# A change to a kernel

A Trainium2 kernel in raw Bass. Each change is traced through the code before it is run; then its result is given, and at the end why.

## The inputs

From the reference program:

~~~python
D_MODEL = 1024
BATCH = 1
SEQ = 256
DEPTH = 1
D_RNN = D_MODEL
N_RNN_BLOCKS = 8
RNN_BLOCK = D_RNN // N_RNN_BLOCKS
RNN_CONV_W = 4
LRU_C = 8.0
D_CONF = D_MODEL
CONF_CONV_W = 31
N_GROUPS = 4
EXPERTS_PER_GROUP = 8
N_EXPERTS = N_GROUPS * EXPERTS_PER_GROUP
TOP_K_IN_GROUP = 2
D_EXPERT = 256
RMS_EPS = 1e-6
LN_EPS = 1e-5
SPLITS = (D_RNN, 2 * D_RNN, 2 * D_RNN + D_CONF, 2 * D_RNN + 2 * D_CONF,
          2 * D_RNN + 2 * D_CONF + D_MODEL)
D_IN_PROJ = 2 * D_RNN + 2 * D_CONF + 2 * D_MODEL
kernel_name = "hawk_conformer_hmoe_block"
_drawn_inputs = setup_inputs
def setup_inputs(seed: int = 0) -> dict:
    key = jax.random.key(seed)
    ks = jax.random.split(key, 24)
    f32 = jnp.float32
    L = DEPTH
    def nrm(k, shape, scale):
        return jax.random.normal(k, shape, f32) * scale
    a0 = jax.random.uniform(ks[6], (L, D_RNN), f32, 0.9, 0.999)
    return {
        "x": jax.random.normal(ks[0], (BATCH, SEQ, D_MODEL), f32),
        "g_mix": 1.0 + nrm(ks[1], (L, D_MODEL), 0.01),
        "w_in": nrm(ks[2], (L, D_MODEL, D_IN_PROJ), D_MODEL ** -0.5),
        "rnn_conv_w": nrm(ks[3], (L, RNN_CONV_W, D_RNN), RNN_CONV_W ** -0.5),
        "rnn_conv_b": nrm(ks[4], (L, D_RNN), 0.01),
        "lru_w_r": nrm(ks[5], (L, N_RNN_BLOCKS, RNN_BLOCK, RNN_BLOCK), RNN_BLOCK ** -0.5),
        "lru_b_r": nrm(ks[7], (L, N_RNN_BLOCKS, RNN_BLOCK), 0.01),
        "lru_w_i": nrm(ks[8], (L, N_RNN_BLOCKS, RNN_BLOCK, RNN_BLOCK), RNN_BLOCK ** -0.5),
        "lru_b_i": nrm(ks[9], (L, N_RNN_BLOCKS, RNN_BLOCK), 0.01),
        "lru_a_param": jnp.log(a0) - jnp.log1p(-a0),
        "w_rnn_out": nrm(ks[10], (L, D_RNN, D_MODEL), D_RNN ** -0.5),
        "conf_conv_w": nrm(ks[11], (L, CONF_CONV_W, D_CONF), CONF_CONV_W ** -0.5),
        "conf_conv_b": nrm(ks[12], (L, D_CONF), 0.01),
        "conf_ln_g": 1.0 + nrm(ks[13], (L, D_CONF), 0.01),
        "conf_ln_b": nrm(ks[14], (L, D_CONF), 0.01),
        "w_conf_out": nrm(ks[15], (L, D_CONF, D_MODEL), D_CONF ** -0.5),
        "w_out": nrm(ks[16], (L, D_MODEL, D_MODEL), D_MODEL ** -0.5),
        "g_ffn": 1.0 + nrm(ks[17], (L, D_MODEL), 0.01),
        "w_group_router": nrm(ks[18], (L, D_MODEL, N_GROUPS), D_MODEL ** -0.5),
        "b_group_router": nrm(ks[19], (L, N_GROUPS), 0.01),
        "w_expert_router": nrm(ks[20], (L, D_MODEL, N_EXPERTS), D_MODEL ** -0.5),
        "b_expert_router": nrm(ks[21], (L, N_EXPERTS), 0.01),
        "w_gate": nrm(ks[22], (L, N_EXPERTS, D_MODEL, D_EXPERT), D_MODEL ** -0.5),
        "w_up": nrm(ks[23], (L, N_EXPERTS, D_MODEL, D_EXPERT), D_MODEL ** -0.5),
        "w_down": nrm(jax.random.fold_in(key, 99), (L, N_EXPERTS, D_EXPERT, D_MODEL), D_EXPERT ** -0.5),
        "g_final": 1.0 + nrm(jax.random.fold_in(key, 100), (D_MODEL,), 0.01),
    }
def setup_inputs(seed=0):
    import zlib
    import numpy as np
    out = dict(_drawn_inputs(seed))
    spreads = {}
    factors = {'g_mix': 12.03,
     'rnn_conv_b': 8.801,
     'lru_b_r': 36.98,
     'lru_b_i': 29.551,
     'conf_ln_g': 200.0,
     'conf_ln_b': 200.0,
     'b_group_router': 21.568,
     'b_expert_router': 64.0,
     'g_final': 181.31,
     'conf_conv_b': 8.0,
     'g_ffn': 8.0}
    for name, (base, spread) in spreads.items():
        noise = np.random.default_rng([zlib.crc32(name.encode()), seed]).standard_normal(out[name].shape)
        drawn = base * np.exp(spread * noise) if base else spread * noise
        out[name] = __import__('jax').numpy.asarray(drawn.astype(out[name].dtype))
    for name, factor in factors.items():
        out[name] = (out[name] * factor).astype(out[name].dtype)
    return out
~~~

## The kernel

This version passes the check below. Parts that the changes do not touch are left out, as marked.

~~~python
from contextlib import ExitStack
import concourse.bass as bass
from concourse import mybir
F32 = mybir.dt.float32
F32R = mybir.dt.float32r
BF16 = mybir.dt.bfloat16
I32 = mybir.dt.int32
ALU = mybir.AluOpType
ACT = mybir.ActivationFunctionType
ENG = mybir.EngineType
AX = mybir.AxisListType.X
P = 128
T = 256
TC = T // P
D = 1024
KC = D // P
CONVW = 31
RNNW = 4
LRU_C = 8.0
RMS_EPS = 1e-6
LN_EPS = 1e-5
NG = 4
NE = 32
PER_GROUP = NE // NG
FE = 256
FC = FE // P
SLOTS = 64
QUAD = 4
NQ = NE // QUAD
PANEL = 2048
PN = PANEL // KC
SEG = D // PN
NMIX = 9 * SEG
UNITS = 6
RING = 8
SPAN = 4
SPAN_UNITS = SPAN * UNITS
EXTRA = 20
LOW = 6
K_RNN, K_GELU, K_GA, K_GB, K_YA, K_YB, K_WOUT = (n * SEG for n in range(2, 9))
SPLIT = [1, 2, 3] + list(range(K_GA, NMIX))
HI_SLOT, MIX_SLOT = SEG, 2 * SEG
R_GMIX, R_RCB, R_RCW, R_BR, R_BI, R_A, R_CCB, R_LNG, R_LNB, R_GFFN, R_CCW = 0, 1, 2, 6, 7, 8, 9, 10, 11, 12, 13
NROW = R_CCW + CONVW
def bcast(ap, axis, n):
    shape = list(ap.shape)
    shape[axis] = n
    return ap.broadcast_to(shape)
def build(nc, x, g_mix, w_in, rnn_conv_w, rnn_conv_b, lru_w_r, lru_b_r, lru_w_i, lru_b_i, lru_a_param,
# ... lines 50 to 54 left out
    def sb(name, shape, dt=F32, where=None):
        return (where or stack).enter_context(nc.sbuf_tensor(name, shape, dt))
    def loop(engine, lo, hi):
        return nc.Fori(lo, hi, engines=(engine,), hint_back_edge=True)
    def sem(name):
        return stack.enter_context(nc.semaphore(name))
    with stack:
# ... lines 62 to 65 left out
            hres = sb("hres", [P, TC, D], F32, alias)
            actT = sb("actT", [P, KC, T], F32, alias)
        extra = sb("extra", [P, 2, PANEL])
        par = sb("par", [P, KC, NROW])
        ident = sb("ident", [P, P])
        ones = sb("ones", [P, P])
# ... lines 72 to 75 left out
        stat = sb("stat", [P, 20])
# ... lines 77 to 84 left out
        u_hi = sb("u_hi", [P, KC, T], F32R, mixer_mem)
        u_lo = sb("u_lo", [P, KC, T], F32R, mixer_mem)
        MIXER = [("bufG", 0), ("cpad", CONVW - 1), ("bufC", 0), ("bufA", RNNW - 1), ("gateA", 0),
# ... lines 88 to 91 left out
        bufG_r, cpad_r, bufC_r, bufA_r, gateA_r, _, _, _ = (
            sb(name + "_r", [P, KC, T + pad], F32R, mixer_mem) for name, pad in MIXER)
        vecs = bufB[0:NROW, 0:4, :].rearrange("p a b -> p (a b)")
        rdiag = bufD[:, 0, :].rearrange("p (t a) -> p t a", t=TC)
        lruw = gateB[:, :, :].rearrange("p (w a) (h j) -> p w (a h) j", w=2, h=2)
        lsc = sb("lsc", [P, 8, KC], F32, mixer_mem)
        cacc = sb("cacc", [P, 2, T], F32, mixer_mem)
        lnw = sb("lnw", [P, 3, T], F32, mixer_mem)
# ... lines 100 to 122 left out
        ps = stack.enter_context(nc.psum_tensor("ps", [P, 8, 512], F32))
        x_in = [sem(f"x_in{tc}") for tc in range(TC)]
        vec_in = sem("vec_in")
# ... lines 126 to 133 left out
        gp_step = sem("gp_step")
        dve_step = sem("dve_step")
        act_step = sem("act_step")
        dve_rdiag = sem("dve_rdiag")
        pe_rstd = sem("pe_rstd")
        dve_rstd = sem("dve_rstd")
        dve_u = sem("dve_u")
        pe_par = sem("pe_par")
        par_ready = sem("par_ready")
        act_ssq = sem("act_ssq")
        dve_var = sem("dve_var")
        act_std = sem("act_std")
        act_whi = sem("act_whi")
        dve_wlo = sem("dve_wlo")
        act_split = sem("act_split")
        dve_split = sem("dve_split")
# ... lines 150 to 154 left out
        pe_chunk = sem("pe_chunk")
        act_evac = sem("act_evac")
# ... lines 157 to 212 left out
        def rows_by_chunk(w):
            return w.rearrange("(k p) n -> p k n", p=P)
        win_v = rows_by_chunk(w_in[0])
        tail_v = [rows_by_chunk(w[0]) for w in (w_rnn_out, w_conf_out, w_out)]
        SEG_RNN, SEG_GELU, SEG_CVAL, SEG_CGATE, SEG_GA, SEG_GB = range(6)
        C_HALVES = (slice(0, KC // 2), slice(KC // 2, KC))
        def unit(u):
            return ring[:, 2 * u:2 * u + 2, :] if u < LOW else ring_high[:, 2 * (u - LOW):2 * (u - LOW) + 2, :]
        def slot_kn(t, s):
            return t[:, s, :].rearrange("p (k n) -> p k n", k=KC)
        param_rows = [(R_GMIX, g_mix), (R_CCW, conf_conv_w[0]), (R_RCW, rnn_conv_w[0]), (R_RCB, rnn_conv_b),
                      (R_CCB, conf_conv_b), (R_GFFN, g_ffn),
                      (R_BR, lru_b_r.rearrange("l h j -> l (h j)")),
                      (R_BI, lru_b_i.rearrange("l h j -> l (h j)")), (R_A, lru_a_param),
                      (R_LNG, conf_ln_g), (R_LNB, conf_ln_b)]
        block = stack.enter_context(nc.Block())
        @block.sync
        def _(sp):
            for tc in range(TC):
                sp.dma_start(hres[:, tc, :], x_v[:, tc, :]).then_inc(x_in[tc], 16)
            for r, v in param_rows[:5]:
                sp.dma_start(vecs[r:r + v.shape[0], :], v).then_inc(vec_in, 16)
            def load_unit(g, n):
                pair, part = n % UNITS // 3, n % 3
                dst, full = (extra[:, :, :], extra_full) if n == EXTRA else (unit(n % RING), ex_full[n % RING])
                for j in range(2):
                    e = g % NQ * QUAD + (2 * pair + j)
                    for h in range(2):
                        if part < 2:
                            src = (w_gate, w_up)[h][0, bass.ds(e, 1), :, :].rearrange("a (k p) n -> p (a k) n", p=P)
                            src = src[:, part * KC // 2:(part + 1) * KC // 2, :]
                            d = dst.rearrange("p a (k n) -> p (a k) n", n=4 * FE)[:, :, (2 * j + h) * FE:(2 * j + h + 1) * FE]
                        else:
                            src = w_down[0, bass.ds(e, 1), :, :].rearrange("a (f p) n -> p (a f) n", p=P)[:, h, :]
                            d = dst[:, j, h * D:(h + 1) * D]
                        sp.dma_start(d, src).then_inc(full, 16)
            def place_free(first, n):
                if n % SPAN_UNITS == (EXTRA + RING) % SPAN_UNITS:
                    return
                before = n - (SPAN_UNITS if n == EXTRA else RING)
                g, pair, part = first + before // UNITS, before % UNITS // 3, before % 3
                if part < 2:
                    sp.wait_ge((pe_gu_half, pe_gu)[part], g * 2 + (pair + 1))
                else:
                    sp.wait_ge(pe_down, g * 2 + (pair + 2))
            order = [(seg, p) for p in range(SEG) for seg in (SEG_CVAL, SEG_CGATE)]
            order += [(seg, p) for seg in (SEG_RNN, SEG_GELU, SEG_GA, SEG_GB, 6, 7, 8) for p in range(SEG)]
            for k in range(NMIX):
                if k >= SEG:
                    sp.wait_ge(pe_chunk, KC + 2 * (k - SEG + 1))
                seg, p = order[k]
                if seg < 6:
                    src = win_v[:, :, seg * D + p * PN: seg * D + (p + 1) * PN]
                else:
                    src = tail_v[seg - 6][:, :, p * PN:(p + 1) * PN]
                sp.dma_start(slot_kn(ring, MIX_SLOT + k % SEG), src).then_inc(mixw_full[k % SEG], 16)
                if k in (K_RNN, K_RNN + SEG // 2):
                    load_unit(0, (k - K_RNN) // 2)
                if k == K_YB + 1:
                    load_unit(LOW // UNITS, LOW)
            sp.wait_ge(pe_chunk, KC + 8 * KC)
            sp.wait_ge(dve_yb, 1)
            sp.dma_start(gffn[:, :], bcast(g_ffn, 0, P)).then_inc(gains_in, 16)
            sp.dma_start(gfin[:, :], bcast(g_final.rearrange("(a d) -> a d", a=1), 0, P)).then_inc(gains_in, 16)
            load_unit((LOW + 1) // UNITS, LOW + 1)
            for p in (1, 3):
                sp.wait_ge(pe_wout, 2 * (p + 1))
                for s in (HI_SLOT + p, MIX_SLOT + p):
                    load_unit(0, s // 2)
            sp.wait_ge(pe_h_in, 1)
            load_unit(EXTRA // UNITS, EXTRA)
            sp.wait_ge(dve_rankT, 1)
            for q in range(NQ):
                sp.dma_start(rank_q[:, q, :], rankT[q * QUAD:(q + 1) * QUAD, :]).then_inc(rankq_in, 16)
            for n in range(RING, SPAN_UNITS):
                if n != EXTRA:
# ... lines 289 to 303 left out
        def _(gp):
            n = [0]
            def link(ins):
                n[0] += 1
                ins.then_inc(gp_step, 1)
                gp.wait_ge(gp_step, n[0])
            link(gp.memset(ident[:, :], 0.0))
            link(gp.memset(ones[:, :], 1.0))
            link(gp.affine_select(out=ident[:, :], in_=ident[:, :], compare_op=ALU.not_equal, fill=1.0, base=0,
                                  pattern=[[-1, P]], channel_multiplier=1))
            link(gp.memset(ones_b[:, :], 1.0))
            link(gp.affine_select(out=tri_b[:, :], in_=ones_b[:, :], compare_op=ALU.is_gt, fill=0.0, base=0,
                                  pattern=[[1, P]], channel_multiplier=-1))
            link(gp.memset(bufA[:, :, 0:RNNW - 1], 0.0))
            link(gp.memset(cpad[:, :, 0:CONVW - 1], 0.0))
            link(gp.iota(iota_s[:, :], pattern=[[1, SLOTS]], base=1, channel_multiplier=0,
                         allow_small_or_imprecise_dtypes=True))
            link(gp.iota(desc[:, :], pattern=[[-1, NE]], base=NE, channel_multiplier=0,
                         allow_small_or_imprecise_dtypes=True))
            for half in (slice(0, SLOTS), slice(SLOTS, P)):
                link(gp.iota(slot_no[half, :], pattern=[[0, 1]], base=1, channel_multiplier=1,
                             allow_small_or_imprecise_dtypes=True))
            link(gp.tensor_scalar(selT[:, :, :].rearrange("p a (b t) -> p (a b) t", b=TC),
                                  bcast(ones[:, :].rearrange("p (a t) -> p a t", a=1), 1, 2 * TC),
                                  0.0, None, ALU.mult))
            gp.memset(wslot[:, :], 0.0).then_inc(dve_ws, 1)
            gp.wait_ge(dve_ws, 1)
            link(gp.memset(pair_row[:, :, :], 0.0))
            link(gp.affine_select(out=pair_row[:, :, :].rearrange("q a (b s) -> q (a b) s", b=2),
                                  in_=pair_row[:, :, :].rearrange("q a (b s) -> q (a b) s", b=2),
                                  compare_op=ALU.not_equal, fill=1.0, base=0,
                                  pattern=[[-1, QUAD], [0, SLOTS]], channel_multiplier=1))
            gp.wait_ge(mixw_full[SEG - 1], 16)
            gp.dma_start(lruw[:, 0, :, :], lru_w_r[0].rearrange("h i j -> i h j")).then_inc(lruw_in, 16)
            gp.dma_start(lruw[:, 1, :, :], lru_w_i[0].rearrange("h i j -> i h j")).then_inc(lruw_in, 16)
            gp.dma_start(wrt[:, :, 0:NG], rows_by_chunk(w_group_router[0])).then_inc(router_in, 16)
            gp.dma_start(wrt[:, :, NG:], rows_by_chunk(w_expert_router[0])).then_inc(router_in, 16)
            gp.dma_start(brt[:, 0:NG], bcast(b_group_router, 0, P)).then_inc(router_in, 16)
            gp.dma_start(brt[:, NG:], bcast(b_expert_router, 0, P)).then_inc(router_in, 16)
        @block.scalar
        def _(act):
            for r, v in param_rows[5:]:
                act.dma_start(vecs[r:r + v.shape[0], :], v).then_inc(vec_in, 16)
            def ready(func, n):
                act.activation(stat[:, 16 + n:17 + n], ones[:, 0:1], func)
            act.wait_ge(gp_step, 2)
            ready(ACT.Sqrt, 0)
            for tc in range(TC):
                act.wait_ge(x_in[tc], 16)
                act.activation(gateA[:, 4 * tc:4 * tc + 4, :].rearrange("p a b -> p (a b)"), hres[:, tc, :], ACT.Square,
                               accum_out=stat[:, tc:tc + 1]).then_inc(act_ssq, 1)
            act.wait_ge(dve_var, 1)
            act.activation(stat[:, 4:6], stat[:, 2:4], ACT.Sqrt).then_inc(act_std, 1)
            act.wait_ge(pe_chunk, KC)
            act.wait_ge(par_ready, 1)
            for c in range(KC):
                act.activation(actT[:, c, :], ps[:, c % 4, c // 4 * T:(c // 4 + 1) * T], ACT.Copy,
                               scale=par[:, c, R_GMIX:R_GMIX + 1]).then_inc(act_evac, 1)
            def take_conformer(i):
                for b in range(4):
                    act.wait_ge(pe_chunk, i * 4 + (KC + b + 1))
                    c = bass.ds(i * 2 + b % 2, 1)
                    d = cpad[:, c, CONVW - 1:] if b < 2 else gateA[:, c, :]
                    act.activation(d.rearrange("p a b -> p (a b)"), ps[:, b, 0:T],
                                   ACT.Copy if b < 2 else ACT.Sigmoid).then_inc(act_evac, 1)
            def weight_hi(k):
                act.wait_ge(mixw_full[k % SEG], 16 * (k // SEG + 1))
                act.activation(ring_r[:, HI_SLOT + k % SEG, :], ring[:, MIX_SLOT + k % SEG, :], ACT.Copy
                               ).then_inc(act_whi, 1)
            def take_panel(k, func, dst, before=None):
                for m in (2 * k, 2 * k + 1):
                    c = m % KC
                    act.wait_ge(pe_chunk, KC + m + 1)
                    if before:
                        before(c)
                    act.activation(dst[:, c, 0:T], ps[:, m % 4, 0:T], func).then_inc(act_evac, 1)
            def take_ga(p):
                take_panel(K_GA + p, ACT.Sigmoid, gateA, before=lambda c: act.wait_ge(dve_cmul, c + 1))
            def take_gb(p):
                take_panel(K_GB + p, ACT.Sigmoid, gateB)
            def take_ya(p):
                take_panel(K_YA + p, ACT.Copy, bufD)
            act.wait_ge(dve_u, KC)
            act.activation(u_hi[:, :, :], actT[:, :, :], ACT.Copy).then_inc(act_split, 1)
            for k in SPLIT[:3]:
                weight_hi(k)
            act.wait_ge(dve_labs, 1)
            act.activation(lsc[:, 1, :], lsc[:, 0, :], ACT.Exp, scale=-1.0).then_inc(act_lexp, 1)
            ready(ACT.Sigmoid, 3)
            def first_taps(i):
                act.wait_ge(dve_cmul, i * 2 + 2)
                for c in (2 * i, 2 * i + 1):
                    act.activation(bufC[:, c, :], cpad[:, c, 0:T], ACT.Identity, scale=par[:, c, R_CCW:R_CCW + 1],
                                   bias=par[:, c, R_CCB:R_CCB + 1]).then_inc(act_ctap, 1)
            def take_rnn(i):
                for b in range(4):
                    c = i * 4 + b
                    act.wait_ge(pe_chunk, 3 * KC + c + 1)
                    act.activation(bufA[:, c, RNNW - 1:], ps[:, b, 0:T], ACT.Copy).then_inc(act_evac, 1)
                    act.wait_ge(act_evac, 3 * KC + c + 1)
                    act.activation(bufB[:, c, :], bufA[:, c, 0:T], ACT.Identity, scale=par[:, c, R_RCW:R_RCW + 1],
                                   bias=par[:, c, R_RCB:R_RCB + 1]).then_inc(act_tap, 1)
            act.wait_ge(gp_step, 7)
            take_conformer(0)
            first_taps(0)
# ... lines 409 to 477 left out
            for p in range(SEG):
                weight_hi(K_YB + 2 + p)
                for c in (2 * p, 2 * p + 1):
                    act.wait_ge(dve_yb, 2 * c + 2)
                    act.activation(bufA_r[:, c, 0:T], gateA[:, c, :], ACT.Copy).then_inc(act_split, 1)
            weight_hi(K_WOUT + 2)
            weight_hi(K_WOUT + 3)
            def squares(p):
                for tc in range(TC):
                    act.wait_ge(dve_h, 2 * p + tc + 1)
                    act.activation(gateB[:, 2 * p + tc, :], hres[:, tc, p * PN:(p + 1) * PN], ACT.Square,
                                   accum_out=ssp[:, tc, p:p + 1]).then_inc(act_ssq, 1)
            def take_hT(p):
                for c in (2 * p, 2 * p + 1):
                    act.wait_ge(pe_hT, c + 1)
                    act.activation(actT[:, c, :], ps[:, c % 2, 0:T], ACT.Copy).then_inc(act_hT, 1)
            ready(ACT.Sqrt, 1)
            for p in range(SEG):
                squares(p)
                if p:
                    take_hT(p - 1)
            act.wait_ge(dve_var, 2)
            act.activation(stat[:, 4:6], stat[:, 2:4], ACT.Sqrt).then_inc(act_std, 1)
            take_hT(SEG - 1)
            act.wait_ge(dve_rstd2, 1)
# ... lines 503 to 513 left out
            def weighted_hi(pair, downs, weights):
                act.wait_ge(pe_down, downs)
                act.wait_ge(dve_ws, weights)
                act.activation(y_hi[:, :], ps[:, 6:8, :].rearrange("p a b -> p (a b)"), ACT.Copy,
                               scale=wslot[:, pair:pair + 1]).then_inc(act_yhi, 1)
            act.wait_ge(dve_rankT, 1)
            with loop(ENG.Activation, 0, n_rounds * NQ) as g:
# ... lines 521 to 542 left out
            for tc in range(TC):
# ... lines 544 to 546 left out
                act.wait_ge(dve_fin, 2 * tc + 1)
                act.activation(stat[:, 4 + tc:5 + tc], stat[:, 2 + tc:3 + tc], ACT.Sqrt).then_inc(act_fstd, 1)
        @block.vector
        def _(v):
            n = [0]
            def step(ins):
                n[0] += 1
                ins.then_inc(dve_step, 1)
                return n[0]
            def link(ins):
                v.wait_ge(dve_step, step(ins))
            def weight_lo(k):
                v.wait_ge(act_whi, SPLIT.index(k) + 1)
                v.tensor_tensor(ring_r[:, MIX_SLOT + k % SEG, :], ring[:, MIX_SLOT + k % SEG, :],
                                ring_r[:, HI_SLOT + k % SEG, :].bitcast(F32), ALU.subtract).then_inc(dve_wlo, 1)
            def operand_lo(count, lo, full, hi):
                v.wait_ge(act_split, count)
                v.tensor_tensor(lo, full, hi.bitcast(F32), ALU.subtract).then_inc(dve_split, 1)
            v.wait_ge(act_ssq, TC)
            v.tensor_scalar(stat[:, 2:4], stat[:, 0:2], 1.0 / D, RMS_EPS, ALU.mult, ALU.add
                            ).then_inc(dve_var, 1)
            v.wait_ge(pe_par, 1)
            v.tensor_copy(par[:, :, :].rearrange("p k r -> p (k r)"), ps[:, 7, 0:KC * NROW]).then_inc(par_ready, 1)
            v.wait_ge(act_std, 1)
            link(v.reciprocal(stat[:, 6:8], stat[:, 4:6]))
            v.wait_ge(gp_step, 3)
            for tc in range(TC):
                v.tensor_scalar(rdiag[:, tc, :], ident[:, :], stat[:, 6 + tc:7 + tc], None, ALU.mult
                                ).then_inc(dve_rdiag, 1)
            v.wait_ge(pe_rstd, 1)
            v.tensor_copy(lnw[:, 2, :], ps[:, 6, 0:T]).then_inc(dve_rstd, 1)
            v.wait_ge(dve_rstd, 1)
            for c in range(KC):
                v.wait_ge(act_evac, c + 1)
                v.tensor_tensor(actT[:, c, :], actT[:, c, :], lnw[:, 2, :], ALU.mult).then_inc(dve_u, 1)
            v.wait_ge(par_ready, 1)
            a_par = par[:, :, R_A:R_A + 1].rearrange("p k r -> p (k r)")
            link(v.tensor_scalar(lsc[:, 2, :], a_par, -1.0, None, ALU.mult))
            v.tensor_tensor(lsc[:, 0, :], lsc[:, 2, :], a_par, ALU.max).then_inc(dve_labs, 1)
            v.wait_ge(dve_u, KC)
            operand_lo(1, u_lo[:, :, :], actT[:, :, :], u_hi[:, :, :])
            for k in SPLIT[:3]:
                weight_lo(k)
            v.wait_ge(act_lexp, 1)
# ... lines 591 to 601 left out
            v.scalar_tensor_tensor(out=lsc[:, 7, :], in0=lsc[:, 6, :], scalar=-2.0 * LRU_C,
                                   in1=lsc[:, 3, :], op0=ALU.mult, op1=ALU.add).then_inc(dve_lsc, 1)
            def conv(lo, hi, src, acc, dst, taps, w_row, b_row, before, done, between={}, first=0, start=None):
                per = 2 * (taps - 1 - first)
                base = n[0] - lo * per
# ... lines 607 to 626 left out
            def gated(i):
                v.wait_ge(act_evac, i * 4 + (KC + 4))
                for j in range(2):
                    cc = bass.ds(i * 2 + j, 1)
                    c = cpad[:, cc, CONVW - 1:].rearrange("p a b -> p (a b)")
                    v.tensor_tensor(c, c, gateA[:, cc, :].rearrange("p a b -> p (a b)"), ALU.mult
                                    ).then_inc(dve_cmul, 1)
            def conformer_conv(lo, hi, before, **how):
                conv(lo, hi, cpad, lambda c, j: cacc[:, j:j + 1, :], lambda c, j: cpad[:, c, CONVW - 1:],
                     CONVW, R_CCW, R_CCB, before, dve_conv, **how)
# ... lines 637 to 641 left out
            def tap_and_sums(i):
                v.wait_ge(act_ctap, i * 2 + 2)
                v.wait_ge(dve_conv, i * 2)
# ... lines 645 to 649 left out
            def input_and_sums(i):
                v.wait_ge(dve_cmul, KC)
                v.wait_ge(dve_conv, KC - 2)
# ... lines 653 to 702 left out
            for p in range(SEG):
                for tc in range(TC):
                    v.wait_ge(pe_wout, 2 * p + tc + 1)
                    hcol = hres[:, tc, p * PN:(p + 1) * PN]
                    v.tensor_tensor(hcol, hcol, ps[:, 4 + tc, 0:PN], ALU.add).then_inc(dve_h, 1)
                if p == 0:
                    weight_lo(K_WOUT + 3)
# ... lines 710 to 715 left out
                for tc in range(TC):
                    v.wait_ge(dve_h, 2 * p + tc + 1)
                    cols = slice(p * PN, (p + 1) * PN)
                    v.tensor_tensor(hg[:, tc, cols], hres[:, tc, cols], gffn[:, cols], ALU.mult).then_inc(dve_hg, 1)
            v.wait_ge(act_ssq, TC + 2 * SEG)
            link(v.tensor_reduce(stat[:, 0:2], ssp[:, :, :], AX, ALU.add))
            v.tensor_scalar(stat[:, 2:4], stat[:, 0:2], 1.0 / D, RMS_EPS, ALU.mult, ALU.add).then_inc(dve_var, 1)
            v.wait_ge(act_std, 2)
            v.reciprocal(stat[:, 6:8], stat[:, 4:6]).then_inc(dve_rstd2, 1)
            v.wait_ge(dve_rstd2, 1)
            def hn_low(tc, half):
                cols = slice(half * D // 2, (half + 1) * D // 2)
                v.wait_ge(act_hn, tc + 1)
                v.scalar_tensor_tensor(out=hn_lo[:, tc, cols], in0=hg[:, tc, cols], scalar=stat[:, 6 + tc:7 + tc],
                                       in1=hn_hi[:, tc, cols].bitcast(F32), op0=ALU.mult, op1=ALU.subtract
                                       ).then_inc(dve_hn, 1)
            def col(k):
                return stat[:, k:k + TC].rearrange("p (t a) -> p t a", a=1)
# ... lines 734 to 741 left out
            def first_of(dst, src, top, width, tmp):
                link(v.tensor_tensor(rt[:, tmp, :, 0:width], src, bcast(top, 2, width), ALU.is_equal))
                d = bcast(desc[:, 0:width].rearrange("p (a w) -> p a w", a=1), 1, TC)
                link(v.tensor_tensor(rt[:, tmp, :, 0:width], rt[:, tmp, :, 0:width], d, ALU.mult))
                link(v.tensor_reduce(stat[:, 14:16], rt[:, tmp, :, 0:width], AX, ALU.max))
                link(v.tensor_tensor(dst, rt[:, tmp, :, 0:width], bcast(col(14), 2, width), ALU.is_equal))
# ... lines 748 to 774 left out
            def fill_sel(q):
                for tc in range(TC):
                    ins = v.tensor_tensor(
                        sel[:, tc, :].rearrange("p (e s) -> p e s", s=SLOTS),
                        bcast(rank[:, tc, q].rearrange("p (e a) -> p e a", a=1), 2, SLOTS),
                        bcast(iota_s[:, :].rearrange("p (a s) -> p a s", a=1), 1, QUAD), ALU.is_equal)
                return ins
# ... lines 782 to 813 left out
            def weighted_lo(pair, yhis):
                v.wait_ge(act_yhi, yhis)
                v.scalar_tensor_tensor(out=y_lo[:, :], in0=ps[:, 6:8, :].rearrange("p a b -> p (a b)"),
                                       scalar=wslot[:, pair:pair + 1], in1=y_hi[:, :].bitcast(F32),
                                       op0=ALU.mult, op1=ALU.subtract).then_inc(dve_ylo, 1)
# ... lines 819 to 850 left out
            for tc in range(TC):
# ... lines 852 to 854 left out
                v.wait_ge(act_fstd, tc + 1)
                v.reciprocal(stat[:, 6 + tc:7 + tc], stat[:, 4 + tc:5 + tc]).then_inc(dve_fin, 1)
                v.wait_ge(dve_fin, 2 * tc + 2)
                for half in range(2):
# ... lines 859 to 861 left out
                                           op0=ALU.mult, op1=ALU.mult).then_inc(dve_out, 1)
        @block.tensor
        def _(pe):
            def keep_warm(n):
                for _ in range(n):
                    pe.matmul(ps[:, 5, 0:P], ones[:, :], ones[:, :], start=True, stop=True)
            pe.wait_ge(gp_step, 3)
            keep_warm(7)
            for tc in range(TC):
                pe.wait_ge(x_in[tc], 16)
                for c in range(KC):
                    last = pe.transpose(ps[:, c % 4, c // 4 * T + tc * P:c // 4 * T + (tc + 1) * P],
                                        hres[:, tc, c * P:(c + 1) * P], ident[:, :])
            last.then_inc(pe_chunk, KC)
            pe.wait_ge(vec_in, 16 * 11)
            for c in range(KC):
                last = pe.transpose(ps[:, 7, c * NROW:(c + 1) * NROW], vecs[:, c * P:(c + 1) * P],
                                    ident[0:NROW, 0:NROW])
            last.then_inc(pe_par, 1)
            keep_warm(6)
            for tc in range(TC):
                pe.wait_ge(dve_rdiag, tc + 1)
                last = pe.matmul(ps[:, 6, tc * P:(tc + 1) * P], ones[:, :], rdiag[:, tc, :], start=True, stop=True)
            last.then_inc(pe_rstd, 1)
            keep_warm(7)
            def whole_panel(s, p, first=False):
                pe.wait_ge(mixw_full[p], s * 16 + 16)
                w = slot_kn(ring, MIX_SLOT + p)
                for m in (2 * p, 2 * p + 1):
                    pe.wait_ge(act_evac, s * KC + max(KC + m - 3, KC))
                    for k in range(KC):
                        if first:
                            pe.wait_ge(dve_u, k + 1)
                        last = pe.matmul(ps[:, m % 4, 0:T], w[:, k, (m % 2) * P:(m % 2 + 1) * P],
                                         actT[:, k, :], start=(k == 0), stop=(k == KC - 1))
                    last.then_inc(pe_chunk, 1)
            def split_products(dst, w_hi, w_lo, x_hi, x_lo, before=None):
                for k in range(KC):
                    if before:
                        before(k)
                    pe.matmul(dst, w_hi(k), x_hi(k), start=(k == 0), stop=False)
                    pe.matmul(dst, w_hi(k), x_lo(k), start=False, stop=False)
                    last = pe.matmul(dst, w_lo(k), x_hi(k), start=False, stop=(k == KC - 1))
                return last
            def split_panel(k, x_hi, x_lo, before):
                pe.wait_ge(dve_wlo, SPLIT.index(k) + 1)
                w_hi, w_lo = slot_kn(ring_r, HI_SLOT + k % SEG), slot_kn(ring_r, MIX_SLOT + k % SEG)
                for m in (2 * k, 2 * k + 1):
                    before(m)
                    cols = slice((m % 2) * P, (m % 2 + 1) * P)
                    split_products(ps[:, m % 4, 0:T], lambda c: w_hi[:, c, cols], lambda c: w_lo[:, c, cols],
                                   lambda c: x_hi[:, c, 0:T], lambda c: x_lo[:, c, 0:T]).then_inc(pe_chunk, 1)
            def evac_bank(m):
                pe.wait_ge(act_evac, KC + max(m - 3, 0))
            whole_panel(0, 0, first=True)
            pe.wait_ge(dve_split, 1)
            for k in SPLIT[:3]:
                split_panel(k, u_hi, u_lo, evac_bank)
            with loop(ENG.PE, 1, K_GA // SEG) as s:
                for p in range(SEG):
                    whole_panel(s, p)
            def recurrence_gates():
                pe.wait_ge(lruw_in, 32)
                for m in range(2 * KC):
                    c, w = m // 2, m % 2
                    if w == 0:
                        pe.wait_ge(dve_conv4, c + 1)
                    if m >= 4:
                        pe.wait_ge(act_lru, m - 3)
                    pe.matmul(ps[:, 4 + m % 4, 0:T], lruw[:, w, c, :], bufB[:, c, :], start=True, stop=True
                              ).then_inc(pe_lru, 1)
            def channel_sums(src, bank):
                for c in range(KC):
                    last = pe.matmul(ps[:, bank, 0:T], ones[:, :], src[:, c, :], start=(c == 0), stop=(c == KC - 1))
                last.then_inc(pe_sum, 1)
# ... lines 937 to 943 left out
                if k == K_YA - 1:
                    pe.wait_ge(act_sq, 1)
                    channel_sums(bufB, 5)
            pe.wait_ge(dve_split, 2)
            for k in range(K_YA, K_YB):
                split_panel(k, bufA_r, bufG_r, evac_bank)
            pe.wait_ge(dve_split, 4)
            def yb_bank(m):
                m -= 2 * K_YB
                if m < 4:
                    pe.wait_ge(act_evac, 8 * KC + m - 3)
                else:
                    pe.wait_ge(dve_yb, 2 * (m - 3) - 1)
            for k in range(K_YB, K_WOUT):
                split_panel(k, cpad_r, bufC_r, yb_bank)
            def h_transposes(p):
                for c in (2 * p, 2 * p + 1):
                    if c >= 2:
                        pe.wait_ge(act_hT, c - 1)
                    for tc in range(TC):
                        pe.wait_ge(dve_h, 2 * p + tc + 1)
                        last = pe.transpose(ps[:, c % 2, tc * P:(tc + 1) * P], hres[:, tc, c * P:(c + 1) * P],
                                            ident[:, :])
                    last.then_inc(pe_hT, 1)
            def logits(p):
                for c in (2 * p, 2 * p + 1):
                    pe.wait_ge(act_hT, c + 1)
                    for tc in range(TC):
                        last = pe.matmul(ps[:, 2 + tc, 0:NG + NE], actT[:, c, tc * P:(tc + 1) * P], wrt[:, c, :],
                                         start=(c == 0), stop=(c == KC - 1))
                return last
            for p in range(SEG):
                pe.wait_ge(dve_wlo, SPLIT.index(K_WOUT + p) + 1)
                w_hi, w_lo = slot_kn(ring_r, HI_SLOT + p), slot_kn(ring_r, MIX_SLOT + p)
                for tc in range(TC):
                    if p:
                        pe.wait_ge(dve_h, 2 * (p - 1) + tc + 1)
                    tok = slice(tc * P, (tc + 1) * P)
                    split_products(ps[:, 4 + tc, 0:PN], lambda k: bufA_r[:, k, tok], lambda k: gateA_r[:, k, tok],
                                   lambda k: w_hi[:, k, :], lambda k: w_lo[:, k, :],
                                   before=(lambda k: pe.wait_ge(dve_split, 4 + k + 1)) if p == tc == 0 else None
                                   ).then_inc(pe_wout, 1)
                if p >= 1:
                    h_transposes(p - 1)
# ... lines 988 to 993 left out
            logits(SEG - 1).then_inc(pe_logit, 1)
            pe.wait_ge(gp_step, 14)
            for b in (6, 7):
                last = pe.matmul(ps[:, b, :], selT[:, 0, 0:P], selT[:, :, :].rearrange("p a t -> p (a t)"),
# ... lines 998 to 1020 left out
            def scatter(pair, y, halves=(0, 1), stop=False):
                for nn in halves:
                    for tc in range(TC):
                        last = pe.matmul(ps[:, 2 * tc + nn, :], selT[:, pair, tc * P:(tc + 1) * P],
                                         y[:, nn * 512:(nn + 1) * 512], start=False, stop=stop,
                                         skip_group_check=True)
                last.then_inc(pe_scat, 1)
# ... lines 1028 to 1033 left out
                def wait_unit(n):
                    n += u * UNITS
                    if n == EXTRA:
                        pe.wait_ge(extra_full, i * 64 + 64)
                        return extra
                    loads = SPAN_UNITS // RING - (n % RING == EXTRA % RING)
                    pe.wait_ge(ex_full[n % RING], i * (64 * loads) + 64 * (n // RING + 1))
                    return unit(n % RING)
# ... lines 1042 to 1112 left out
_INS = ["x", "g_mix", "w_in", "rnn_conv_w", "rnn_conv_b", "lru_w_r", "lru_b_r", "lru_w_i", "lru_b_i",
# ... lines 1114 to 1116 left out
def kernel(**inputs):
# ... lines 1118 to 1122 left out
    for name in _INS:
        a = np.ascontiguousarray(inputs[name])
        arrays[f"in_{name}"] = a
        args.append(nc.dram_tensor(f"in_{name}", a.shape, mybir.dt.from_np(a.dtype), kind="ExternalInput").ap())
    shape = inputs["x"].shape
    out = nc.dram_tensor("out", shape, F32, kind="ExternalOutput").ap()
# ... lines 1129 to 1132 left out
~~~

## The check

Each version is built for the chip and then run in the instruction-level simulator with its race detector on. The run must end, and the outputs must be finite and agree with the reference within bounds. A version can fail by a data race, a semaphore race, a deadlock, NaN or inf, wrong values, a read of memory that it has not written, or a refusal by the build. The simulator fills memory that was never written with NaN and refuses most reads of bytes that still belong to an earlier tile.

## Change 1, to the kernel above

~~~diff
--- before.py
+++ after.py
@@ -92,7 +92,8 @@
         bufG_r, cpad_r, bufC_r, bufA_r, gateA_r, _, _, _ = (
             sb(name + "_r", [P, KC, T + pad], F32R, mixer_mem) for name, pad in MIXER)
         vecs = bufB[0:NROW, 0:4, :].rearrange("p a b -> p (a b)")
-        rdiag = bufD[:, 0, :].rearrange("p (t a) -> p t a", t=TC)
+        gmix = bufD[:, 0:4, :].rearrange("p a b -> p (a b)")
+        u_tok = bufC[:, :, :].rearrange("p (t a) b -> p t (a b)", t=TC)
         lruw = gateB[:, :, :].rearrange("p (w a) (h j) -> p w (a h) j", w=2, h=2)
         lsc = sb("lsc", [P, 8, KC], F32, mixer_mem)
         cacc = sb("cacc", [P, 2, T], F32, mixer_mem)
@@ -134,10 +135,12 @@
         gp_step = sem("gp_step")
         dve_step = sem("dve_step")
         act_step = sem("act_step")
-        dve_rdiag = sem("dve_rdiag")
-        pe_rstd = sem("pe_rstd")
+        gmix_in = sem("gmix_in")
         dve_rstd = sem("dve_rstd")
-        dve_u = sem("dve_u")
+        dve_utok = sem("dve_utok")
+        pe_uT = sem("pe_uT")
+        act_uT = sem("act_uT")
+        dve_uT = sem("dve_uT")
         pe_par = sem("pe_par")
         par_ready = sem("par_ready")
         act_ssq = sem("act_ssq")
@@ -216,6 +219,8 @@
         tail_v = [rows_by_chunk(w[0]) for w in (w_rnn_out, w_conf_out, w_out)]
         SEG_RNN, SEG_GELU, SEG_CVAL, SEG_CGATE, SEG_GA, SEG_GB = range(6)
         C_HALVES = (slice(0, KC // 2), slice(KC // 2, KC))
+        def uT_pair(t, b):
+            return t[:, 2 * b:2 * b + 2, :].rearrange("p a b -> p (a b)")
         def unit(u):
             return ring[:, 2 * u:2 * u + 2, :] if u < LOW else ring_high[:, 2 * (u - LOW):2 * (u - LOW) + 2, :]
         def slot_kn(t, s):
@@ -230,8 +235,6 @@
         def _(sp):
             for tc in range(TC):
                 sp.dma_start(hres[:, tc, :], x_v[:, tc, :]).then_inc(x_in[tc], 16)
-            for r, v in param_rows[:5]:
-                sp.dma_start(vecs[r:r + v.shape[0], :], v).then_inc(vec_in, 16)
             def load_unit(g, n):
                 pair, part = n % UNITS // 3, n % 3
                 dst, full = (extra[:, :, :], extra_full) if n == EXTRA else (unit(n % RING), ex_full[n % RING])
@@ -266,6 +269,9 @@
                 else:
                     src = tail_v[seg - 6][:, :, p * PN:(p + 1) * PN]
                 sp.dma_start(slot_kn(ring, MIX_SLOT + k % SEG), src).then_inc(mixw_full[k % SEG], 16)
+                if k == 0:
+                    for r, v in param_rows[:5]:
+                        sp.dma_start(vecs[r:r + v.shape[0], :], v).then_inc(vec_in, 16)
                 if k in (K_RNN, K_RNN + SEG // 2):
                     load_unit(0, (k - K_RNN) // 2)
                 if k == K_YB + 1:
@@ -342,6 +348,7 @@
             gp.dma_start(brt[:, NG:], bcast(b_expert_router, 0, P)).then_inc(router_in, 16)
         @block.scalar
         def _(act):
+            act.dma_start(gmix, bcast(g_mix, 0, P)).then_inc(gmix_in, 16)
             for r, v in param_rows[5:]:
                 act.dma_start(vecs[r:r + v.shape[0], :], v).then_inc(vec_in, 16)
             def ready(func, n):
@@ -352,13 +359,14 @@
                 act.wait_ge(x_in[tc], 16)
                 act.activation(gateA[:, 4 * tc:4 * tc + 4, :].rearrange("p a b -> p (a b)"), hres[:, tc, :], ACT.Square,
                                accum_out=stat[:, tc:tc + 1]).then_inc(act_ssq, 1)
-            act.wait_ge(dve_var, 1)
-            act.activation(stat[:, 4:6], stat[:, 2:4], ACT.Sqrt).then_inc(act_std, 1)
-            act.wait_ge(pe_chunk, KC)
-            act.wait_ge(par_ready, 1)
-            for c in range(KC):
-                act.activation(actT[:, c, :], ps[:, c % 4, c // 4 * T:(c // 4 + 1) * T], ACT.Copy,
-                               scale=par[:, c, R_GMIX:R_GMIX + 1]).then_inc(act_evac, 1)
+                act.wait_ge(dve_var, tc + 1)
+                act.activation(stat[:, 4 + tc:5 + tc], stat[:, 2 + tc:3 + tc], ACT.Sqrt).then_inc(act_std, 1)
+            for b in range(2):
+                act.wait_ge(pe_uT, b + 1)
+                act.activation(uT_pair(actT, b), ps[:, 4 + b, :], ACT.Copy).then_inc(act_uT, 1)
+            for b in range(4):
+                act.wait_ge(pe_uT, b + 1)
+                act.activation(uT_pair(u_hi, b), ps[:, 4 + b, :], ACT.Copy).then_inc(act_evac, 2)
             def take_conformer(i):
                 for b in range(4):
                     act.wait_ge(pe_chunk, i * 4 + (KC + b + 1))
@@ -383,8 +391,6 @@
                 take_panel(K_GB + p, ACT.Sigmoid, gateB)
             def take_ya(p):
                 take_panel(K_YA + p, ACT.Copy, bufD)
-            act.wait_ge(dve_u, KC)
-            act.activation(u_hi[:, :, :], actT[:, :, :], ACT.Copy).then_inc(act_split, 1)
             for k in SPLIT[:3]:
                 weight_hi(k)
             act.wait_ge(dve_labs, 1)
@@ -496,7 +502,7 @@
                 squares(p)
                 if p:
                     take_hT(p - 1)
-            act.wait_ge(dve_var, 2)
+            act.wait_ge(dve_var, TC + 1)
             act.activation(stat[:, 4:6], stat[:, 2:4], ACT.Sqrt).then_inc(act_std, 1)
             take_hT(SEG - 1)
             act.wait_ge(dve_rstd2, 1)
@@ -560,31 +566,32 @@
                 v.tensor_tensor(ring_r[:, MIX_SLOT + k % SEG, :], ring[:, MIX_SLOT + k % SEG, :],
                                 ring_r[:, HI_SLOT + k % SEG, :].bitcast(F32), ALU.subtract).then_inc(dve_wlo, 1)
             def operand_lo(count, lo, full, hi):
-                v.wait_ge(act_split, count)
+                v.wait_ge(act_split, count - 1)
                 v.tensor_tensor(lo, full, hi.bitcast(F32), ALU.subtract).then_inc(dve_split, 1)
-            v.wait_ge(act_ssq, TC)
-            v.tensor_scalar(stat[:, 2:4], stat[:, 0:2], 1.0 / D, RMS_EPS, ALU.mult, ALU.add
-                            ).then_inc(dve_var, 1)
+            for tc in range(TC):
+                v.wait_ge(act_ssq, tc + 1)
+                v.tensor_scalar(stat[:, 2 + tc:3 + tc], stat[:, tc:tc + 1], 1.0 / D, RMS_EPS, ALU.mult, ALU.add
+                                ).then_inc(dve_var, 1)
+                v.wait_ge(act_std, tc + 1)
+                v.reciprocal(stat[:, 6 + tc:7 + tc], stat[:, 4 + tc:5 + tc]).then_inc(dve_rstd, 1)
+                v.wait_ge(dve_rstd, tc + 1)
+                if tc == 0:
+                    v.wait_ge(gmix_in, 16)
+                v.scalar_tensor_tensor(out=u_tok[:, tc, :], in0=hres[:, tc, :], scalar=stat[:, 6 + tc:7 + tc],
+                                       in1=gmix, op0=ALU.mult, op1=ALU.mult).then_inc(dve_utok, 1)
+            for b in (2, 3):
+                v.wait_ge(pe_uT, b + 1)
+                v.tensor_copy(uT_pair(actT, b), ps[:, 4 + b, :]).then_inc(dve_uT, 1)
+            for b in range(4):
+                v.wait_ge(act_evac, 2 * b + 2)
+                v.tensor_tensor(uT_pair(u_lo, b), ps[:, 4 + b, :], uT_pair(u_hi, b).bitcast(F32), ALU.subtract
+                                ).then_inc(dve_split, 1)
             v.wait_ge(pe_par, 1)
             v.tensor_copy(par[:, :, :].rearrange("p k r -> p (k r)"), ps[:, 7, 0:KC * NROW]).then_inc(par_ready, 1)
-            v.wait_ge(act_std, 1)
-            link(v.reciprocal(stat[:, 6:8], stat[:, 4:6]))
-            v.wait_ge(gp_step, 3)
-            for tc in range(TC):
-                v.tensor_scalar(rdiag[:, tc, :], ident[:, :], stat[:, 6 + tc:7 + tc], None, ALU.mult
-                                ).then_inc(dve_rdiag, 1)
-            v.wait_ge(pe_rstd, 1)
-            v.tensor_copy(lnw[:, 2, :], ps[:, 6, 0:T]).then_inc(dve_rstd, 1)
-            v.wait_ge(dve_rstd, 1)
-            for c in range(KC):
-                v.wait_ge(act_evac, c + 1)
-                v.tensor_tensor(actT[:, c, :], actT[:, c, :], lnw[:, 2, :], ALU.mult).then_inc(dve_u, 1)
             v.wait_ge(par_ready, 1)
             a_par = par[:, :, R_A:R_A + 1].rearrange("p k r -> p (k r)")
             link(v.tensor_scalar(lsc[:, 2, :], a_par, -1.0, None, ALU.mult))
             v.tensor_tensor(lsc[:, 0, :], lsc[:, 2, :], a_par, ALU.max).then_inc(dve_labs, 1)
-            v.wait_ge(dve_u, KC)
-            operand_lo(1, u_lo[:, :, :], actT[:, :, :], u_hi[:, :, :])
             for k in SPLIT[:3]:
                 weight_lo(k)
             v.wait_ge(act_lexp, 1)
@@ -720,7 +727,7 @@
             v.wait_ge(act_ssq, TC + 2 * SEG)
             link(v.tensor_reduce(stat[:, 0:2], ssp[:, :, :], AX, ALU.add))
             v.tensor_scalar(stat[:, 2:4], stat[:, 0:2], 1.0 / D, RMS_EPS, ALU.mult, ALU.add).then_inc(dve_var, 1)
-            v.wait_ge(act_std, 2)
+            v.wait_ge(act_std, TC + 1)
             v.reciprocal(stat[:, 6:8], stat[:, 4:6]).then_inc(dve_rstd2, 1)
             v.wait_ge(dve_rstd2, 1)
             def hn_low(tc, half):
@@ -862,39 +869,38 @@
                                            op0=ALU.mult, op1=ALU.mult).then_inc(dve_out, 1)
         @block.tensor
         def _(pe):
-            def keep_warm(n):
+            def keep_warm(n, bank=5):
                 for _ in range(n):
-                    pe.matmul(ps[:, 5, 0:P], ones[:, :], ones[:, :], start=True, stop=True)
+                    pe.matmul(ps[:, bank, 0:P], ones[:, :], ones[:, :], start=True, stop=True)
             pe.wait_ge(gp_step, 3)
-            keep_warm(7)
+            keep_warm(12, bank=3)
             for tc in range(TC):
-                pe.wait_ge(x_in[tc], 16)
+                pe.wait_ge(dve_utok, tc + 1)
                 for c in range(KC):
-                    last = pe.transpose(ps[:, c % 4, c // 4 * T + tc * P:c // 4 * T + (tc + 1) * P],
-                                        hres[:, tc, c * P:(c + 1) * P], ident[:, :])
-            last.then_inc(pe_chunk, KC)
-            pe.wait_ge(vec_in, 16 * 11)
-            for c in range(KC):
-                last = pe.transpose(ps[:, 7, c * NROW:(c + 1) * NROW], vecs[:, c * P:(c + 1) * P],
-                                    ident[0:NROW, 0:NROW])
-            last.then_inc(pe_par, 1)
-            keep_warm(6)
-            for tc in range(TC):
-                pe.wait_ge(dve_rdiag, tc + 1)
-                last = pe.matmul(ps[:, 6, tc * P:(tc + 1) * P], ones[:, :], rdiag[:, tc, :], start=True, stop=True)
-            last.then_inc(pe_rstd, 1)
-            keep_warm(7)
+                    last = pe.transpose(ps[:, 4 + c // 2, c % 2 * T + tc * P:c % 2 * T + (tc + 1) * P],
+                                        u_tok[:, tc, c * P:(c + 1) * P], ident[:, :])
+                    if tc == TC - 1 and c % 2:
+                        last.then_inc(pe_uT, 1)
+            keep_warm(1, bank=3)
+            def parameter_columns():
+                pe.wait_ge(vec_in, 16 * 11)
+                pe.wait_ge(dve_split, 4)
+                for c in range(KC):
+                    last = pe.transpose(ps[:, 7, c * NROW:(c + 1) * NROW], vecs[:, c * P:(c + 1) * P],
+                                        ident[0:NROW, 0:NROW])
+                last.then_inc(pe_par, 1)
             def whole_panel(s, p, first=False):
                 pe.wait_ge(mixw_full[p], s * 16 + 16)
                 w = slot_kn(ring, MIX_SLOT + p)
                 for m in (2 * p, 2 * p + 1):
-                    pe.wait_ge(act_evac, s * KC + max(KC + m - 3, KC))
+                    if not first:
+                        pe.wait_ge(act_evac, s * KC + max(KC + m - 3, KC))
                     for k in range(KC):
-                        if first:
-                            pe.wait_ge(dve_u, k + 1)
+                        if first and k % 2 == 0:
+                            pe.wait_ge(act_uT if k < 4 else dve_uT, k % 4 // 2 + 1)
                         last = pe.matmul(ps[:, m % 4, 0:T], w[:, k, (m % 2) * P:(m % 2 + 1) * P],
                                          actT[:, k, :], start=(k == 0), stop=(k == KC - 1))
-                    last.then_inc(pe_chunk, 1)
+                    last.then_inc(pe_chunk, KC + 1 if first and m == 0 else 1)
             def split_products(dst, w_hi, w_lo, x_hi, x_lo, before=None):
                 for k in range(KC):
                     if before:
@@ -914,7 +920,7 @@
             def evac_bank(m):
                 pe.wait_ge(act_evac, KC + max(m - 3, 0))
             whole_panel(0, 0, first=True)
-            pe.wait_ge(dve_split, 1)
+            parameter_columns()
             for k in SPLIT[:3]:
                 split_panel(k, u_hi, u_lo, evac_bank)
             with loop(ENG.PE, 1, K_GA // SEG) as s:
@@ -944,10 +950,10 @@
                 if k == K_YA - 1:
                     pe.wait_ge(act_sq, 1)
                     channel_sums(bufB, 5)
-            pe.wait_ge(dve_split, 2)
+            pe.wait_ge(dve_split, 4 + 1)
             for k in range(K_YA, K_YB):
                 split_panel(k, bufA_r, bufG_r, evac_bank)
-            pe.wait_ge(dve_split, 4)
+            pe.wait_ge(dve_split, 4 + 3)
             def yb_bank(m):
                 m -= 2 * K_YB
                 if m < 4:
@@ -981,7 +987,7 @@
                     tok = slice(tc * P, (tc + 1) * P)
                     split_products(ps[:, 4 + tc, 0:PN], lambda k: bufA_r[:, k, tok], lambda k: gateA_r[:, k, tok],
                                    lambda k: w_hi[:, k, :], lambda k: w_lo[:, k, :],
-                                   before=(lambda k: pe.wait_ge(dve_split, 4 + k + 1)) if p == tc == 0 else None
+                                   before=(lambda k: pe.wait_ge(dve_split, 4 + 3 + k + 1)) if p == tc == 0 else None
                                    ).then_inc(pe_wout, 1)
                 if p >= 1:
                     h_transposes(p - 1)
~~~

### Trace

1. Hunks in order.
- Names: `rdiag` goes. `gmix` is bufD[:, 0:4], 1024 columns. `u_tok` is bufC viewed as 2 x 1024.
- Semaphores: `dve_rdiag`, `pe_rstd`, `dve_u` go. `gmix_in`, `dve_utok`, `pe_uT`, `act_uT`, `dve_uT` come.
- `uT_pair(t, b)`: chunks 2b and 2b+1, 512 columns.
- sync: five `vecs` loads move after panel 0.
- scalar: a `gmix` DMA; per-tc Sqrt; actT pairs 0 and 1 and u_hi pairs 0 to 3 read from banks 4 to 7; the old evacuation and u_hi copy go; `dve_var` wait becomes TC+1.
- vector: `operand_lo` waits `count - 1`; per-tc statistics and u_tok; actT pairs 2 and 3; four u_lo pieces; rdiag path removed; `act_std` wait becomes TC+1.
- tensor: transposes of u_tok into banks 4 to 7, `parameter_columns`, new first-panel waits and increments, `dve_split` thresholds +3.

2. Views. bufC has pad 0 in MIXER, so 8 x 256 splits as (t=2, a=4) x 256, giving 2 rows of 1024. `gmix` is 4 x 256 = 1024, the width of g_mix; bufD's own MIXER entry is in the left-out lines, and only its first four chunks are used. `bcast(g_mix, 0, P)` turns (1, 1024) into (128, 1024), the form used for g_ffn. SBUF grows by nothing and semaphores by two net.

3. Statistics handshake. tc=0: ACT Square raises `act_ssq` to 1; DVE writes stat 2 and raises `dve_var` to 1; ACT Sqrt writes stat 4, `act_std` 1; DVE reciprocal writes stat 6, `dve_rstd` 1, and waits for it before using it as a pointer scalar. The Trainium skill warns that such a scalar is read stale without a semaphore; `v.wait_ge(dve_rstd, tc + 1)` supplies it. tc=1 gives 2 everywhere. ACT does not wait for u_tok, and DVE waits only for ACT's current tc, so there is no cycle. Does DVE read hres before the DMA lands? ACT waited for `x_in[tc]` before the Square whose `act_ssq` DVE awaits. Later totals: `dve_var` 3 and `act_std` 3 match TC+1; `act_ssq` is still 2 after this phase.

4. u_tok. `hres * rstd * gmix` has two SBUF tensors from partition 0. `gmix_in` reaches 16 from its one DMA and is awaited at tc=0. DVE's removed `gp_step` 3 guarded ident; PE, the remaining reader, keeps `pe.wait_ge(gp_step, 3)`.

5. Transposes. c=0: bank 4, columns 0:128 for tc=0 and 128:256 for tc=1. c=3: bank 5, columns 256 to 511. c=7: bank 7, columns 256 to 511. A bank is exactly 512 fp32. `pe_uT` rises at tc=1 for c=1,3,5,7, to 4. Bank 4+b holds chunk 2b then 2b+1, the order of `uT_pair(actT, b)`. Each pair's tc=0 half is written earlier by PE, whose matmuls complete in program order.

6. Who reads the banks? ACT: banks 4, 5 to actT, then 4 to 7 to u_hi. DVE: banks 6, 7 to actT, then 4 to 7 to u_lo, each after `act_evac` 2b+2. u_lo for b waits 2, 4, 6, 8, so it never precedes its own u_hi. Could DVE's copy of bank 6 meet ACT's u_hi read of bank 6? Both wait only for `pe_uT` 3; nothing else orders them. The Trainium skill's PSUM page says simultaneous reads by two engines of one bank and quadrant also collide. Here is the time: ACT must first do four 512-column copies (two actT, two u_hi), at about 0.6 µs each, hence over 2 µs after `pe_uT` 1. DVE's two copies of 512 fp32 take roughly 0.65 µs each and start when banks 6 and 7 are ready, a few transposes later. DVE finishes bank 6 well before ACT reaches it, and bank 7 with a margin as well. The bytes are only read, so there is no data ordering to violate. This stays a narrow risk on timing, not a certain failure.

7. PE reuse of those banks. `parameter_columns` writes bank 7 after `dve_split` 4; the fourth u_lo came after `act_evac` 8, so both engines are finished with bank 7. DVE's actT copies precede it too, and PE awaited `dve_uT` 2. keep_warm uses bank 3 before any panel; panel 0 uses banks 0 and 1.

8. First panel. k=0: `act_uT` 1; k=2: `act_uT` 2; k=4: `dve_uT` 1; k=6: `dve_uT` 2. Those are pairs 0, 1, 2, 3 of actT. Without `act_evac` the banks 0 and 1 have had no reader. `pe_chunk` jumps to 9 at m=0 and 10 at m=1; `take_conformer` waits 9 and 10, and sync's k=4 waits 8+2=10. The former increment of 8 is thus folded in, and the only printed waiter on 8 was removed.

9. Split panels. u_hi and u_lo complete by `dve_split` 4, and `evac_bank(2)` waits `act_evac` 8 = 4 x 2. `evac_bank(4)` waits 9, the first conformer evacuation, as earlier. u_hi is written as F32R by ACT, u_lo by DVE with one PSUM input.

10. Deadlock walk. PE after panel 0 needs `vec_in` 176: 5 sync plus 6 scalar loads, the sync ones issued after k=0 and before any `pe_chunk` wait. DVE reaches `pe_par` after u_lo, which needs only ACT's u_hi. Then par, `dve_labs`, weight_lo 1 to 3. ACT does weight_hi before waiting for `dve_labs`; weights 1 to 3 need only their DMAs. Mutual waits all resolve.

11. Removed `act.wait_ge(par_ready, 1)`: does ACT still read par safely in `first_taps` and `take_rnn`? `act.wait_ge(dve_labs, 1)` comes earlier on ACT, and DVE raised it after par_ready. The same chain orders vecs (read by PE before `pe_par`) before ACT's bufB writes. u_tok in bufC is overwritten by first_taps after ACT saw `pe_uT` 4. gmix is last read before `dve_labs`.

12. Counters. `act_split` loses its first increment; `operand_lo` subtracts one, so count 2 waits 1. `dve_split` had 1 for u and now 4: 2 becomes 5, 4 becomes 7, 4+k+1 becomes 7+k+1. The left-out ACT and DVE stretches might hold other waits on these; none is printed. The DVE `link` count falls by one; `conv` takes `base = n[0] - lo * per`, so it follows, its remaining lines being left out.

13. Values. Scaling by rstd and gain now precedes the transpose instead of following it, which changes only the fp32 rounding order. R_GMIX still occupies its row, so par's layout stays.

14. Weighing: no certain fault. The riskiest access is bank 6/7 read by DVE for actT and by ACT for u_hi, kept apart by ACT's four earlier copies; the riskiest data overwrite, bank 7, is closed by `pe.wait_ge(dve_split, 4)`. The forecast is that the version passes.

Verdict before the run: it passes the check (chance of passing: 83 in 100).

### Result

The version failed with a data race.

~~~text
PsumBankConflict: PSUM bank conflict (core 0): Activation READ(ps) and the earlier DVE READ(ps) both use PSUM bank 6, partitions 0-31, and nothing orders them: the earlier instruction is DVE instruction #7 and engine Activation is only synchronized with DVE instructions through #6.
Prior Instruction I-1172 : DVE TensorCopy wait:S[pe_uT]>=3 out=[dt.float32@actT_set+1024:[[2048, 128], [1, 512]]] in=[dt.float32@ps_set+3072:[[4096, 128], [1, 512]]]  update:S[dve_uT]++1
Current Instruction I-690 : ACT Activation out=[dt.float32r@u_hi_set+1024:[[2048, 128], [1, 512]]] in=[dt.float32@ps_set+3072:[[4096, 128], [1, 512]], 0, 1, 0] func=ActivationFunctionType.Copy  update:S[act_evac]+=2
~~~

## Trying a fix

Step 6 found it and excused it by timing. I-1172 is the `dve_uT` copy for `b = 2`, DVE #7; I-690 is ACT's `u_hi` read of bank 6, synchronized only through #6. `b = 3` repeats it on bank 7. ACT must await the matching `dve_uT` count.

~~~diff
--- before.py
+++ after.py
@@ -367,4 +367,6 @@
             for b in range(4):
                 act.wait_ge(pe_uT, b + 1)
+                if b >= 2:
+                    act.wait_ge(dve_uT, b - 1)
                 act.activation(uT_pair(u_hi, b), ps[:, 4 + b, :], ACT.Copy).then_inc(act_evac, 2)
             def take_conformer(i):
~~~

ACT now waits for `dve_uT` 1 before bank 6 and 2 before bank 7, so each DVE copy is complete first. No counter total changes. No cycle arises: those copies need only `pe_uT`, and DVE reaches its `act_evac` waits after both. The `u_lo` reads already follow `u_hi` in every bank. What remains is a second fault behind the first, most likely a wait on a renumbered semaphore in the left-out lines. Chance of passing: 87 in 100.

The patched version passed the check.

The run confirms that ordering ACT's `u_hi` reads behind DVE's `dve_uT` copies clears the report; the patched version was not run on a chip. The patch cures the fault for banks 6 and 7, though no run tested each wait alone. It gives up only the freedom of ACT's pieces 2 and 3 to start before those copies end. The forecast's remaining risk was a guess at left-out lines, and no such fault showed.

## Why change 1 failed

The deciding rule is in the message and on the Trainium skill's PSUM page: two engines on one bank and quadrant need an order, reads included. Before the change ACT alone evacuated banks 0 to 3, and `u_hi` and `u_lo` were made from `actT` in SBUF, so these operands gave DVE and ACT no PSUM bank to share.

On a chip, overlap would raise `PSUM_COLLISION` and mostly return wrong data to the readers. Whether the two reads overlap in time there was not run; only the missing order is certain.

The trace in hindsight. Step 6 went wrong. It found the pair, wrote "nothing else orders them", and cited the rule that colliding reads count, then closed on estimated durations: "DVE finishes bank 6 well before ACT reaches it". Durations are not order, and a DVE held up before its copy could meet ACT's read. Its remark that the bytes "are only read, so there is no data ordering to violate" set aside the bank rule it had just cited. Comparing the waits would have settled it: both sides wait on `pe_uT` b + 1, and no printed ACT wait in the failing version names `dve_uT`.

Step 14 repeated the error with "kept apart by ACT's four earlier copies" and "no certain fault". The `u_lo` reads do not share the gap, since they wait on `act_evac` 2b + 2. Step 7's order for bank 7 against PE holds, and so does step 2's semaphore count.

To carry over. When a change lets two engines access the same quadrant of one PSUM bank, reads included, look for a chain of waits from the end of one access to the start of the other, directly or through a third engine; a shared wait on the TensorE producer, or an estimate of durations, does not order them.
